# A change to a kernel

A Trainium2 kernel in raw Bass for eight cores. Each change is traced through the code before it is run; then its result is given, and at the end why.

## The inputs

From the reference program:

~~~python
D_MODEL = 1024
BATCH = 8
SEQ = 2048
DEPTH = 2
SG_WIDTH = D_MODEL // 2
SG_CHUNK = 128
SG_GROUPS = 4
CV_WIDTH = D_MODEL // 2
CV_KERNEL = 31
HEAD_DIM = 64
N_Q_HEADS = D_MODEL // 2 // HEAD_DIM
N_KV_HEADS = N_Q_HEADS // 4
Q_WIDTH = N_Q_HEADS * HEAD_DIM
KV_WIDTH = N_KV_HEADS * HEAD_DIM
WINDOW = 128
ROPE_THETA = 10000.0
SC_WIDTH = D_MODEL // 2
SC_KERNEL = 3
N_BRANCH = 4
BRANCH_WIDTH = D_MODEL // 2
D_FF = -(-8 * D_MODEL // (3 * 256)) * 256
EPS = 1e-6
_PROJ_WIDTHS = (2 * SG_WIDTH, 2 * CV_WIDTH, Q_WIDTH, KV_WIDTH, KV_WIDTH, 3 * SC_WIDTH, N_BRANCH * D_MODEL)
PROJ_WIDTH = sum(_PROJ_WIDTHS)
PROJ_SPLITS = tuple(sum(_PROJ_WIDTHS[:i + 1]) for i in range(len(_PROJ_WIDTHS) - 1))
kernel_name = "hybrid_gated_four_mixer_block"
def setup_inputs(seed: int = 0) -> dict:
    key = jax.random.key(seed)
    ks = jax.random.split(key, 24)
    f32 = jnp.float32
    nrm = lambda k, shape, scale: jax.random.normal(k, shape, f32) * scale
    gain = lambda k, shape: 1.0 + 0.02 * jax.random.normal(k, shape, f32)
    return {
        "x": nrm(ks[0], (BATCH, SEQ, D_MODEL), 1.0),
        "norm_mix": gain(ks[1], (DEPTH, D_MODEL)),
        "w_in": nrm(ks[2], (DEPTH, D_MODEL, PROJ_WIDTH), D_MODEL ** -0.5),
        "sg_ln_g": gain(ks[3], (DEPTH, SG_WIDTH)),
        "sg_ln_b": nrm(ks[4], (DEPTH, SG_WIDTH), 0.02),
        "sg_w": nrm(ks[5], (DEPTH, SG_GROUPS, SG_CHUNK, SG_CHUNK), SG_CHUNK ** -0.5),
        "sg_b": 1.0 + nrm(ks[6], (DEPTH, SG_GROUPS, SG_CHUNK), 0.1),
        "cv_w": nrm(ks[7], (DEPTH, CV_KERNEL, CV_WIDTH), CV_KERNEL ** -0.5),
        "cv_b": nrm(ks[8], (DEPTH, CV_WIDTH), 0.02),
        "cv_ln_g": gain(ks[9], (DEPTH, CV_WIDTH)),
        "cv_ln_b": nrm(ks[10], (DEPTH, CV_WIDTH), 0.02),
        "attn_sinks": nrm(ks[11], (DEPTH, N_Q_HEADS), 1.0),
        "sc_w": nrm(ks[12], (DEPTH, SC_KERNEL, SC_WIDTH), SC_KERNEL ** -0.5),
        "w_branch": nrm(ks[13], (DEPTH, N_BRANCH, BRANCH_WIDTH, D_MODEL), BRANCH_WIDTH ** -0.5),
        "w_out": nrm(ks[14], (DEPTH, D_MODEL, D_MODEL), 0.5 * D_MODEL ** -0.5),
        "norm_ffn": gain(ks[15], (DEPTH, D_MODEL)),
        "w_gate_up": nrm(ks[16], (DEPTH, D_MODEL, 2 * D_FF), D_MODEL ** -0.5),
        "w_down": nrm(ks[17], (DEPTH, D_FF, D_MODEL), D_FF ** -0.5),
        "norm_final": gain(ks[18], (D_MODEL,)),
    }
~~~

## The kernel

This version passes the check below. Parts that the changes do not touch are left out, as marked.

~~~python
import collections
import contextlib
import itertools
import numpy as np
import concourse.bass as bass
import concourse.mybir as mybir
from concourse.bass_utils import run_bass_kernel_spmd
F32 = mybir.dt.float32
BF16 = mybir.dt.bfloat16
AF = mybir.ActivationFunctionType
ALU = mybir.AluOpType
AX = mybir.AxisListType
D = 1024
S = 2048
NB = 512
HT = 1024
# ... lines 17 to 59 left out
def _host_layout(inp, layers):
# ... lines 61 to 63 left out
    for l in layers:
# ... lines 65 to 79 left out
        for g in range(11):
            cols = []
            for fch in (2 * g, 2 * g + 1):
                cols += list(range(fch * 128, (fch + 1) * 128)) + list(range(DFF + fch * 128, DFF + (fch + 1) * 128))
            gu.append(_rows(inp["w_gate_up"][l][:, cols]).reshape(128, 4096))
# ... lines 85 to 153 left out
        self.at = {}
# ... lines 155 to 163 left out
        self.at[event] = self.count[name]
        return self.sem(event[0]), n
    def done(self, *event):
        return self.step(1, event)
    def landed(self, *event):
        return self.step(16, event)
    def ev(self, *event):
        return self.sem(event[0]), 1 if self.known is None else self.known[event]
# ... lines 172 to 181 left out
        before = self.free[i]
# ... lines 183 to 187 left out
    def at(self, key):
        return 0 if self.known is None else self.known[key]
# ... lines 190 to 200 left out
    for H in range(NP):
# ... lines 202 to 255 left out
def _program(nc, known):
    st = contextlib.ExitStack()
    L = Ledger(nc, st, known and known[0])
    done, landed, ev = L.done, L.landed, L.ev
# ... lines 260 to 292 left out
        at = top[0]
# ... lines 294 to 314 left out
    XCUR = room(32768)
# ... lines 316 to 332 left out
    centred = [view(XCUR + 8192 + c * 2048, (NB,), F32) for c in range(4)]
    V = view(room(2304), (9, 128), BF16)
    YC = room(8192)
    yC = view(YC, (4, HT), BF16)
# ... lines 337 to 347 left out
    FA = [view(room(2048), (NB,), F32) for _ in range(4)]
# ... lines 349 to 355 left out
    fa = Ring(4, places and places["fa"])
# ... lines 357 to 359 left out
    rings = {"banks": banks, "fa": fa, "fd": fd, "hb": hb, "qt": qt}
# ... lines 361 to 371 left out
    def cols(b):
        return slice(b * NB, (b + 1) * NB)
# ... lines 374 to 391 left out
    FIN = ((6, 7), (4, 5), (0, 1), (2, 3))
    AHEAD = (-4, 0, 0, -4)
    def pe_program():
# ... lines 395 to 404 left out
        def xr(H, b):
            return lambda k: XN[H % 2][:, k, cols(b)]
# ... lines 407 to 432 left out
        def glu(H, c, b, ready=None):
# ... lines 434 to 436 left out
            for k in range(8):
                if ready is not None:
                    pe.wait_ge(*ev("n1_x", H, ready, k))
                ins = pe.matmul(bank(g), lhsT=w[:, o + k * 256 + 128:o + k * 256 + 256], rhs=XN[H % 2][:, k, cols(b)], start=k == 0, stop=k == 7)
# ... lines 441 to 466 left out
        def short(H, c, b, between=()):
# ... lines 468 to 572 left out
        def merge(H, j, b, ni):
            y, ready = ((yA, ("mix_y", H, 3, b)), (yD, ("sc_y", H, 3, b)), (yC, ("cl_y", H, b, 3)))[ni]
# ... lines 575 to 584 left out
            dense(bank(p), w, 384, ni * 128, lambda k: y[:, k, cols(b)], 4).then_inc(*done("mg_b", H, j, b, ni))
# ... lines 586 to 590 left out
        def last_branch(H, j, b):
# ... lines 592 to 595 left out
            dense(bank(p), weight(H, "bc")[:, j * 512:(j + 1) * 512], 128, 0, lambda k: yAt[:, k, cols(b)], 4).then_inc(*done("ml_b", H, j, b))
# ... lines 597 to 599 left out
        def output(H, j, b):
# ... lines 601 to 606 left out
            dense(bank(p), weight(H, "o%d" % (j // 4)), 512, j % 4 * 128, lambda k: mergedT[:, k, cols(b)]).then_inc(*done("wo_mm", H, j, b))
# ... lines 608 to 613 left out
        def up(H, f, b, ready=False):
# ... lines 615 to 619 left out
            for k in range(8):
                if ready:
                    pe.wait_ge(*ev("n2_x", H, b, k))
                ins = pe.matmul(bank(g), lhsT=w[:, k * 512 + o:k * 512 + o + 128], rhs=XN[H % 2][:, k, cols(b)], start=k == 0, stop=k == 7)
# ... lines 624 to 637 left out
        def channel_norm_mean(H, b):
            p = take(("cl_1", H, b), ("cl_mean", H, b))
# ... lines 640 to 643 left out
            dense(bank(p), onesb, 0, 0, lambda c: yC[:, c, cols(b)], 4).then_inc(*done("cl_1", H, b))
        def channel_norm_square(H, b):
            p = take(("cl_2", H, b), ("cl_var", H, b))
# ... lines 647 to 649 left out
            pe.matmul(bank(p), lhsT=onesb, rhs=HB[hb.at(("cl", H, b, 3))], start=False, stop=True).then_inc(*done("cl_2", H, b))
# ... lines 651 to 819 left out
        for H in range(NP):
# ... lines 821 to 826 left out
    def act_program():
# ... lines 828 to 833 left out
        def fresh(key, freed):
            i, before = fa.take(key, freed)
            if before is not None:
                ac.wait_ge(*ev(*before))
            return FA[i]
# ... lines 839 to 864 left out
        def n2_square(H, b, k):
# ... lines 866 to 868 left out
            ac.activation(out=s, in_=xcur[:, k, cols(b)], func=AF.Square).then_inc(*done("n2_sq", H, b, k))
# ... lines 870 to 872 left out
        def glu(H, c, b):
            tables(EXPS, GELUS, SILUS)
            ac.wait_ge(*ev("glu_g", H, c, b))
            s = fresh(("glu", H, c, b), ("glu_y", H, c, b))
            ac.activation(out=s, in_=bank(banks.at(("glu_g", H, c, b))), func=AF.Tanh, scale=0.5).then_inc(*done("glu_s", H, c, b))
        def conv_out(c, b):
            ac.wait_ge(*ev("cv_mm", b))
            ac.activation(out=yC[:, c, cols(b)], in_=bank(banks.at(("cv", c, b))), func=AF.Identity,
                          bias=smalls[0][:, SM_CVB + c:SM_CVB + c + 1], scale=0.5).then_inc(*done("cv_y", c, b))
        def conv_done(H, c):
            ac.wait_ge(*ev("tap", H, c, 30))
            ac.activation(out=yC[:, c, :], in_=cacc[c % 2], func=AF.Identity,
                          bias=sm_of(H)[:, SM_CVB + c:SM_CVB + c + 1], scale=0.5).then_inc(*done("conv_y", H, c))
        def short_copy(H, c, b):
            ac.wait_ge(*ev("sc_c", H, c, b))
            cg = fresh(("sc_cg", H, c, b), ("sc_pr", H, c, b))
            ac.copy(out=cg, in_=bank(banks.at(("sc_c", H, c, b)))).then_inc(*done("sc_cg", H, c, b))
        def short_tap(H, c, b):
            ac.wait_ge(*ev("sc_pr", H, c, b))
            a = fresh(("sc_ac", H, c, b), ("sc_y", H, c, b))
            ac.activation(out=a, in_=pr[b][:, 2:2 + NB], func=AF.Identity,
                          scale=sm_of(H)[:, SM_SCW + c * 3 + 2:SM_SCW + c * 3 + 3]).then_inc(*done("sc_ac", H, c, b))
        def short(H, c, b):
            short_copy(H, c, b)
            short_tap(H, c, b)
        def key(H, b):
            ac.wait_ge(*ev("k_mm", H, b))
            s = fresh_half(("k", H, b), ("k_rot", H, b))
            ac.copy(out=s, in_=bank(banks.at(("k", H, b)))).then_inc(*done("k_b", H, b))
        def query(H, i):
            ac.wait_ge(*ev("q_mm", H, i))
            s = fresh_half(("q", H, i), ("q_rot", H, i))
            ac.copy(out=s, in_=bank(banks.at(("q", H, i)))).then_inc(*done("q_b", H, i))
        def values(H, b):
            if b == 0:
                ac.wait_ge(*ev("vp_0", H))
            if b == 1 and not first(H):
                ac.wait_ge(*ev("v_old", H))
            ac.wait_ge(*ev("v_mm", H, b))
            p = bank(banks.at(("v", H, b)), (4, 128))
            ac.copy(out=V[:, 1 + b * 4:5 + b * 4, :], in_=p)
            ac.copy(out=VP[0][0:64, 1 + b * 4:5 + b * 4, :], in_=p[0:64])
            ac.copy(out=VP[1][64:128, 1 + b * 4:5 + b * 4, :], in_=p[64:128]).then_inc(*done("v_cp", H, b))
        def gate_u(H, i):
            if i == 0 and H:
                for j in (6, 7):
                    ac.wait_ge(*ev("xst%d" % j, H - 1, 1))
            tables(GELUS)
            ac.wait_ge(*ev("u_mm", H, i))
            ac.activation(out=uT[:, i // 2, cols(i % 2)], in_=bank(banks.at(("u", H, i))), func=AF.Gelu).then_inc(*done("u_y", H, i))
        def gate_v(H, ti):
            tables(GELUS)
            ac.wait_ge(*ev("gv_mm", H, ti))
            s = fresh(("gv", H, ti), ("gv_v", H, ti))
            ac.activation(out=s, in_=bank(banks.at(("gv", H, ti))), func=AF.Gelu).then_inc(*done("gv_g", H, ti))
        def gate_scale(H, ti):
            if ti == 0 and H:
                for j in (4, 5):
                    ac.wait_ge(*ev("xst%d" % j, H - 1, 1))
            ac.wait_ge(*ev("gv_n", H, ti))
            ac.activation(out=vhat[:, ti, :], in_=FA[fa.at(("gv", H, ti))], func=AF.Identity, bias=gst[:, ti, 10:11],
                          scale=gst[:, ti, 9:10]).then_inc(*done("gv_v", H, ti))
        def channel_square(H, b, c):
            freed = ("cl_d", H, b, max(c, 1)) if c < 2 else (("cl_a", H, b) if c == 2 else ("cl_2", H, b))
            ac.wait_ge(*(ev("conv_y", H, c) if H else ev("cv_y", c, b)))
            s = fresh_half(("cl", H, b, c), freed)
            ac.activation(out=s, in_=yC[:, c, cols(b)], func=AF.Square).then_inc(*done("cl_sq", H, b, c))
        def channel_mean(H, b):
            ac.wait_ge(*ev("cl_1", H, b))
            m = fresh(("cl", H, b), ("cl_c", H, b, 3))
            ac.activation(out=m, in_=bank(banks.at(("cl_1", H, b))), func=AF.Identity, scale=1.0 / 512).then_inc(*done("cl_mean", H, b))
        def channel_root(H, b):
            ac.wait_ge(*ev("cl_var", H, b))
            inverse_root("cl", H, b, rs[b], rs[b], 1.0)
        def channel_out(H, b):
            tables(SILUS)
            for c in range(4):
                ac.wait_ge(*ev("cl_ct", H, b, c))
                ac.activation(out=yC[:, c, cols(b)], in_=FD[fd.at(("cl", H, b, c))] if H else centred[c], func=AF.Silu,
                              bias=sm_of(H)[:, SM_CVLB + c:SM_CVLB + c + 1],
                              scale=sm_of(H)[:, SM_CVG + c:SM_CVG + c + 1]).then_inc(*done("cl_y", H, b, c))
        def soft(H, t, e):
            tables(EXPS, LOGEXP)
            a = ast[:, t % 6, :]
            nk, lo = att_shape(H, t, e)
            p = bank(banks.at(("att_s", H, t, e)), (2, nk))
            if e == 0:
                if t >= 4:
                    ac.wait_ge(*ev("att_t", H, t - 4))
                ac.wait_ge(*ev("att_m", H, t))
            for q in range(2):
                g = e * 2 + q
                ins = ac.activation(out=PU[t % 4][:, q, e, lo:lo + nk], in_=p[:, q, :], func=AF.Exp, bias=a[:, 4 + g:5 + g], scale=0.125,
                                    accum_out=a[:, 8 + g:9 + g])
            ins.then_inc(*done("att_x", H, t, e))
            if e == 1:
                ac.wait_ge(*ev("att_k", H, t))
                ac.activation(out=a[:, 16:20], in_=a[:, 12:16], func=AF.Exp).then_inc(*done("att_e", H, t))
        def turned(H, t):
            s0 = 2 if lone(H, t) else 0
            ac.wait_ge(*ev("att_t", H, t))
            ac.copy(out=PT[t % 4][:, s0:6, :], in_=bank(banks.at(("att_t", H, t)), (6, 128), BF16)[:, s0:6, :]).then_inc(*done("att_pt", H, t))
        def attended(H, t):
            n, hh = divmod(t, 2)
            ac.wait_ge(*ev("att_o", H, t))
            ac.copy(out=yAt[:, hh * 2:hh * 2 + 2, n * 128:(n + 1) * 128].rearrange("p g (e t) -> p e g t", e=2),
                    in_=bank(banks.at(("att_o", H, t)), (2, 2, 64))).then_inc(*done("att_y", H, t))
        def merge(H, j, b, ni):
            tables(EXPS, GELUS, SILUS)
            ac.wait_ge(*ev("mg_g", H, j, b, ni))
            s = fresh(("mg", H, j, b, ni), ("mg_m", H, j, b, ni))
            ac.activation(out=s, in_=bank(banks.at(("mg_g", H, j, b, ni))), func=AF.Tanh, scale=0.5).then_inc(*done("mg_s", H, j, b, ni))
        def merge_last(H, j, b):
            tables(EXPS, GELUS, SILUS)
            ac.wait_ge(*ev("ml_g", H, j, b))
            s = fresh(("ml", H, j, b), ("ml_m", H, j, b))
            ac.activation(out=s, in_=bank(banks.at(("ml_g", H, j, b))), func=AF.Tanh, scale=0.5).then_inc(*done("ml_s", H, j, b))
        def up(H, f, b):
            tables(SILUS)
            ac.wait_ge(*ev("up_g", H, f, b))
            s = fresh(("up", H, f, b), ("up_y", H, f, b))
            ac.activation(out=s, in_=bank(banks.at(("up_g", H, f, b))), func=AF.Silu).then_inc(*done("up_s", H, f, b))
        def ny_square(H, i, j):
            if H == 2:
                n, c0, at = NB, i * NB, i * NB
                freed = ("yp_d", H, i, max(j, 1)) if j < 6 else (("yp_a", H, i) if j == 6 else ("ny_mm", H, i))
            else:
                n, c0 = 256, i * 256
                at = c0 if i == 3 and j >= 4 else i // 2 * NB
# ... lines 1002 to 1010 left out
        def begin():
# ... lines 1012 to 1032 left out
                channel_square(0, 0, c)
            glu(0, 0, 1)
            glu(0, 1, 1)
            channel_mean(0, 0)
            glu(0, 2, 1)
            glu(0, 3, 1)
            short_copy(0, 0, 1)
            channel_root(0, 0)
            channel_out(0, 0)
            short_tap(0, 0, 1)
            key(0, 0)
            values(0, 0)
            key(0, 1)
            values(0, 1)
            short_copy(0, 1, 0)
            short_tap(0, 1, 0)
            for c in range(4):
                conv_out(c, 1)
        def mixers(H):
            if H:
                short_copy(H, 0, 0)
                short_copy(H, 0, 1)
                short_tap(H, 0, 0)
                short_tap(H, 0, 1)
                key(H, 0)
                values(H, 0)
                key(H, 1)
                values(H, 1)
            for i in range(12):
                if 0 <= i + AHEAD[H] < 8:
                    gate_u(H, i + AHEAD[H])
                if i < 8:
                    query(H, i)
                if H == 0 and i > 7:
                    channel_square(0, 1, i - 8)
                if H == 3 and i < 2:
                    ny_root(2, i)
                if H == 0 and i == 3:
                    short(0, 1, 1)
                if H and i in (3, 6):
                    short(H, 1, i // 6)
            for ti in range(8):
                gate_v(H, ti)
                if ti > 1:
                    gate_scale(H, ti - 2)
            gate_scale(H, 6)
            gate_scale(H, 7)
            short(H, 2, 0)
            short(H, 2, 1)
            soft(H, 0, 0)
            soft(H, 0, 1)
            short(H, 3, 0)
            short(H, 3, 1)
            if H == 0:
                channel_mean(0, 1)
            for u, (j, b) in enumerate(units(H)):
# ... lines 1089 to 1094 stand in the diff
                merge(H, j, b, 2)
                if u % 2 == 0 and u:
# ... lines 1097 to 1104 stand in the diff
            more = H + 1 < NP
            merge_last(H, 0, 0)
            merge_last(H, 0, 1)
            attended(H, 14)
            attended(H, 15)
            merge_last(H, 1, 0)
            merge_last(H, 1, 1)
            for k, (j, b) in enumerate(((2, 0), (2, 1), (3, 0), (3, 1))):
                merge_last(H, j, b)
                if more:
                    n1_square(H + 1, 0, 2 * k)
                    n1_square(H + 1, 0, 2 * k + 1)
            for j in range(4, 8):
                merge_last(H, j, 0)
            for j in range(4, 8):
                merge_last(H, j, 1)
                if more and j == 4:
                    n1_root(H + 1, 0)
                elif more:
                    n1_square(H + 1, 1, 2 * j - 10)
                    n1_square(H + 1, 1, 2 * j - 9)
            if more:
                n1_square(H + 1, 1, 6)
                n1_square(H + 1, 1, 7)
                n1_root(H + 1, 1)
            for k in range(8):
                n2_square(H, 0, k)
            if more:
                for j in range(5):
                    n2_square(H, 1, j)
            n2_root(H, 0)
            for j in range(5 if more else 0, 8):
                n2_square(H, 1, j)
            if more:
                glu(H + 1, 0, 0)
                glu(H + 1, 0, 1)
                glu(H + 1, 1, 0)
                n2_root(H, 1)
                glu(H + 1, 1, 1)
                for c in range(2, 4):
                    for b in range(2):
                        glu(H + 1, c, b)
                order = _tap_order()
                taps = 12
                for f in range(22):
                    for b in range(2):
                        up(H, f, b)
                        for c, k in order[taps - _taps_beside(2 * f + b - 1):taps]:
                            if k == 30:
                                conv_done(H + 1, c)
                        taps += _taps_beside(2 * f + b)
            else:
                for b in range(2):
                    for f in range(6):
                        up(H, f, b)
                        if b == 0 and f == 2:
# ... lines 1161 to 1164 left out
        def downs(H):
# ... lines 1166 to 1177 left out
            channel_root(N, 0)
# ... lines 1179 to 1185 left out
            channel_root(N, 1)
# ... lines 1187 to 1211 left out
        for H in range(NP):
# ... lines 1213 to 1218 left out
    def dve_program():
        ve = nc.vector
        tap = [None]
        def fresh(key, freed):
            i, before = fd.take(key, freed)
            if before is not None:
                ve.wait_ge(*ev(*before))
            return FD[i]
        def stt(out, in0, scalar, in1, op0, op1):
            return ve.scalar_tensor_tensor(out=out, in0=in0, scalar=scalar, in1=in1, op0=op0, op1=op1)
        def tt(out, in0, in1, op):
            return ve.tensor_tensor(out=out, in0=in0, in1=in1, op=op)
# ... lines 1231 to 1248 left out
        def diagonals():
# ... lines 1250 to 1252 left out
            tt(diag.rearrange("p k j t -> p (k j) t"), eye, taps, ALU.mult).then_inc(*done("diag"))
        def n1_add(H, b, k):
            s = HB[hb.at(("n1", H, b, k))]
            ve.wait_ge(*ev("n1_sq", H, b, k))
            if k == 1:
                tt(rs[b], HB[hb.at(("n1", H, b, 0))], s, ALU.add).then_inc(*done("n1_d", H, b, 1))
            elif k < 6:
                ve.wait_ge(*ev("n1_d", H, b, k - 1))
                tt(rs[b], rs[b], s, ALU.add).then_inc(*done("n1_d", H, b, k))
            else:
                ve.wait_ge(*ev("n1_d", H, b, k - 1))
                tt(SA[b], rs[b], s, ALU.add).then_inc(*done("n1_a", H, b))
# ... lines 1265 to 1270 left out
        def n2_add(H, b, k):
            s = HB[hb.at(("n2", H, b, k))]
            ve.wait_ge(*ev("n2_sq", H, b, k))
            if k == 1:
                tt(rs[b], HB[hb.at(("n2", H, b, 0))], s, ALU.add).then_inc(*done("n2_d", H, b, 1))
            elif k < 6:
                ve.wait_ge(*ev("n2_d", H, b, k - 1))
                tt(rs[b], rs[b], s, ALU.add).then_inc(*done("n2_d", H, b, k))
            else:
                ve.wait_ge(*ev("n2_d", H, b, k - 1))
                tt(SA[b], rs[b], s, ALU.add).then_inc(*done("n2_a", H, b))
        def n2_scale(H, b, k):
            if k == 0:
                ve.wait_ge(*ev("n2_rs", H, b))
            stt(XN[H % 2][:, k, cols(b)], xcur[:, k, cols(b)], sm_of(H)[:, SM_NFFN + k:SM_NFFN + k + 1], rs[b],
# ... lines 1286 to 1293 left out
        def glu(H, c, b):
            ve.wait_ge(*ev("glu_s", H, c, b))
            ve.wait_ge(*ev("glu_a", H, c, b))
            stt(yglu[:, c, 30 + b * NB:30 + (b + 1) * NB], FA[fa.at(("glu", H, c, b))], 1.0, bank(banks.at(("glu_a", H, c, b))),
# ... lines 1298 to 1360 left out
        def short_mul(H, c, b):
            ve.wait_ge(*ev("sc_h", H, c, b))
            ve.wait_ge(*ev("sc_cg", H, c, b))
            tt(pr[b][:, 2:2 + NB], bank(banks.at(("sc_h", H, c, b))), FA[fa.at(("sc_cg", H, c, b))], ALU.mult).then_inc(*done("sc_pr", H, c, b))
# ... lines 1365 to 1367 left out
        def short_taps(H, c, b):
            ac = FA[fa.at(("sc_ac", H, c, b))]
# ... lines 1370 to 1374 left out
        def short_out(H, c, b):
            ve.wait_ge(*ev("sc_b", H, c, b))
            ve.wait_ge(*ev("sc_u", H, c, b))
            tt(yD[:, c, cols(b)], FA[fa.at(("sc_ac", H, c, b))], bank(banks.at(("sc_b", H, c, b))), ALU.mult).then_inc(*done("sc_y", H, c, b))
# ... lines 1379 to 1384 left out
        def key_a(H, b):
# ... lines 1386 to 1388 left out
            a = fresh(("k_a", H, b), ("k_t", H, b))
            tt(a, bank(banks.at(("k", H, b))), ROPE[min(H, 1)][0][:, cols(b)], ALU.mult).then_inc(*done("k_a", H, b))
        def key_c(H, b):
            ve.wait_ge(*ev("k_rot", H, b))
            c = fresh(("k_c", H, b), ("k_t", H, b))
            tt(c, bank(banks.at(("kr", H, b))), ROPE[min(H, 1)][1][:, cols(b)], ALU.mult).then_inc(*done("k_c", H, b))
# ... lines 1395 to 1403 left out
        def query_a(H, i):
            ve.wait_ge(*ev("q_b", H, i))
            a = fresh(("q_a", H, i), ("q_t", H, i))
            tt(a, bank(banks.at(("q", H, i))), ROPE[min(H, 1)][0][:, cols(i // 4)], ALU.mult).then_inc(*done("q_a", H, i))
        def query_c(H, i):
            ve.wait_ge(*ev("q_rot", H, i))
            c = fresh(("q_c", H, i), ("q_t", H, i))
            tt(c, bank(banks.at(("qr", H, i))), ROPE[min(H, 1)][1][:, cols(i // 4)], ALU.mult).then_inc(*done("q_c", H, i))
# ... lines 1412 to 1421 left out
        def gate_stats(H, ti):
            vg = FA[fa.at(("gv", H, ti))]
# ... lines 1424 to 1429 left out
        def mask(l):
# ... lines 1431 to 1433 left out
            tt(wtril, wtril, mk, ALU.mult).then_inc(*done("wtril", l))
# ... lines 1435 to 1441 left out
        def mix(H, g, b):
# ... lines 1443 to 1445 left out
            gt = fresh(("mix", H, g, b), ("mix_y", H, g, b)).rearrange("p (a b) -> p a b", a=4)
            stt(gt, bank(banks.at(("mix", H, g, b)), (4, 128)), sm_of(H)[:, SM_SGG + g:SM_SGG + g + 1],
                T1[:, g:g + 1, :].to_broadcast([128, 4, 128]), ALU.mult, ALU.add).then_inc(*done("mix_t", H, g, b))
        def soft_max(H, t):
            a = ast[:, t % 6, :]
            hh = t % 2
            if t == 0 and H == 2:
                ve.wait_ge(*ev("const", 1))
            for e in range(2):
                nk, _ = att_shape(H, t, e)
                ve.wait_ge(*ev("att_s", H, t, e))
                ins = ve.tensor_reduce(out=a[:, 2 * e:2 * e + 2], in_=bank(banks.at(("att_s", H, t, e)), (2, nk)), axis=AX.X, op=ALU.max)
            ins.then_inc(*done("att_r", H, t))
            ve.wait_ge(*ev("att_r", H, t))
            stt(a[:, 4:8], a[:, 0:4], -0.125, nsinks[H // 2][:, hh * 4:hh * 4 + 4], ALU.mult, ALU.min).then_inc(*done("att_m", H, t))
            ve.wait_ge(*ev("att_m", H, t))
            tt(a[:, 12:16], a[:, 4:8], sm_of(H)[:, SM_SINK + hh * 4:SM_SINK + hh * 4 + 4], ALU.add).then_inc(*done("att_k", H, t))
        def soft_scale(H, t):
            a = ast[:, t % 6, :]
            pu = PU[t % 4]
            ve.wait_ge(*ev("att_e", H, t))
            tt(a[:, 20:24], a[:, 8:12], a[:, 16:20], ALU.add).then_inc(*done("att_d", H, t))
            ve.wait_ge(*ev("att_d", H, t))
            ve.reciprocal(out=a[:, 24:28], in_=a[:, 20:24]).then_inc(*done("att_i", H, t))
            ve.wait_ge(*ev("att_i", H, t))
            if lone(H, t):
                for q in range(2):
                    ve.memset(pu[:, q, 1, 0:64], 0.0)
            for g in range(4):
                nk, lo = att_shape(H, t, g // 2)
                p = pu[:, g % 2, g // 2, lo:lo + nk]
                ins = ve.tensor_scalar(out=p, in0=p, scalar1=a[:, 24 + g:25 + g], scalar2=None, op0=ALU.mult)
            ins.then_inc(*done("att_p", H, t))
        def merge(H, j, b, ni):
            if ni == 0 and b == 0 and H and j < 4:
                ve.wait_ge(*ev("xst%d" % j, H - 1, 1))
            s = FA[fa.at(("mg", H, j, b, ni))]
            p = bank(banks.at(("mg_b", H, j, b, ni)))
            ve.wait_ge(*ev("mg_s", H, j, b, ni))
            ve.wait_ge(*ev("mg_b", H, j, b, ni))
            m = xcur[:, j, cols(b)] if ni == 0 else fresh(("mg", H, j, b, ni), ("mg_x", H, j, b, ni))
            stt(m, s, 1.0, p, ALU.add, ALU.mult).then_inc(*done("mg_m", H, j, b, ni))
        def merge_last(H, j, b):
            ve.wait_ge(*ev("ml_s", H, j, b))
            ve.wait_ge(*ev("ml_b", H, j, b))
            m = fresh(("ml", H, j, b), ("ml_x", H, j, b))
            stt(m, FA[fa.at(("ml", H, j, b))], 1.0, bank(banks.at(("ml_b", H, j, b))), ALU.add, ALU.mult).then_inc(*done("ml_m", H, j, b))
        def output(H, j, b):
            ve.wait_ge(*(ev("xd%d" % j, H) if b and j >= 4 else ev("xc%d" % j, H)))
            ve.wait_ge(*ev("wo_mm", H, j, b))
            stt(xcur[:, j, cols(b)], bank(banks.at(("wo", H, j, b))), 0.5, xcur[:, j, cols(b)], ALU.mult, ALU.add).then_inc(*done("wo_x", H, j, b))
        def up(H, f, b):
            ve.wait_ge(*ev("up_s", H, f, b))
            ve.wait_ge(*ev("up_u", H, f, b))
            tt(gT[:, f, cols(b)], bank(banks.at(("up_u", H, f, b))), FA[fa.at(("up", H, f, b))], ALU.mult).then_inc(*done("up_y", H, f, b))
        def down(H, j, c0, n=NB):
            ve.wait_ge(*ev("dn_mm", H, j, c0))
            x = xcur[:, j, c0:c0 + n]
            tt(x, x, bank(banks.at(("dn", H, j, c0)), (n,)), ALU.add).then_inc(*done("dn_x", H, j, c0))
        def channel_sub(H, b, c):
            if H:
# ... lines 1507 to 1516 stand in the diff
            ve.wait_ge(*ev("cl_mean", H, b))
            if H:
                sq = fresh(("cl_m", H, b), ("cl_var", H, b))
            else:
                sq = centred[3]
# ... lines 1522 to 1533 stand in the diff
            for c in range(4):
                ct = FD[fd.at(("cl", H, b, c))] if H else centred[c]
                tt(ct, ct, rs[b], ALU.mult).then_inc(*done("cl_ct", H, b, c))
        def final(H, i, c0, n, j):
            r = rs[i] if H == 2 else rs[i // 2][:, i % 2 * 256:i % 2 * 256 + 256]
            x = xcur[:, j, c0:c0 + n]
            ve.wait_ge(*ev("ny_rs", H, i))
            stt(x, x, nfin[:, j:j + 1], r, ALU.mult, ALU.mult).then_inc(*done("fin", H, i, j))
        def ny_add(i, j):
            H = 3
            s = HB[hb.at(("ny", H, i, j))][:, 0:256]
            acc = rs[i // 2][:, i % 2 * 256:i % 2 * 256 + 256]
            ve.wait_ge(*ev("ny_sq", H, i, j))
            if j == 1:
                tt(acc, HB[hb.at(("ny", H, i, 0))][:, 0:256], s, ALU.add).then_inc(*done("ny_d", H, i, 1))
            elif j < 6:
                ve.wait_ge(*ev("ny_d", H, i, j - 1))
                tt(acc, acc, s, ALU.add).then_inc(*done("ny_d", H, i, j))
            else:
                if i >= 2:
                    ve.wait_ge(*ev("ny_mm", H, i - 2))
                ve.wait_ge(*ev("ny_d", H, i, j - 1))
                tt(SA[i % 2][:, 0:256], acc, s, ALU.add).then_inc(*done("ny_a", H, i))
        def final_pair(b, js):
            for j in js:
                final(2, b, b * NB, NB, j)
        def begin():
            setup()
            for i in (0, 2):
                for k in range(8):
                    n1_scale(0, i, k)
            glu_edge(0)
            for c in range(4):
                glu(0, c, 0)
            for k in range(8):
                n1_scale(0, 1, k)
            short(0, 0, 0)
            glu(0, 0, 1)
            glu(0, 1, 1)
            channel_mean(0, 0)
            glu(0, 2, 1)
            glu(0, 3, 1)
            channel_scale(0, 0)
            keep_edge(0)
            constants()
            mask(0)
            short(0, 0, 1)
        def mixers(H):
            if H:
                short_edge(H, 0, 0)
                short_mul(H, 0, 0)
                if not first(H):
                    old_values(H, 0)
                short_keep(H, 0, 0)
                short_edge(H, 0, 1)
                short_taps(H, 0, 0)
                if not first(H):
                    old_values(H, 1)
                short_out(H, 0, 0)
                short_mul(H, 0, 1)
                short_keep(H, 0, 1)
                short_taps(H, 0, 1)
                short_out(H, 0, 1)
            key_a(H, 0)
            key_a(H, 1)
            key_c(H, 0)
            if H == 0:
                for r in range(2):
                    fill_keys(0, r)
# ... lines 1603 to 1610 stand in the diff
                short(0, 1, 0)
                for r in range(2):
                    fill_queries(0, r)
            query_a(H, 0)
            key_put(H, 1)
            for i in range(1, 8):
                query_a(H, i)
                if i > 1:
                    query_put(H, i - 2)
# ... lines 1620 to 1627 stand in the diff
                    short(H, 1, i // 6)
            query_put(H, 6)
            query_c(H, 7)
            gate_stats(H, 0)
            gate_stats(H, 1)
            query_put(H, 7)
            for ti in range(2, 8):
                gate_stats(H, ti)
                if H == 3 and ti in (3, 5):
                    final_pair(ti // 4, FIN[2])
            mix(H, 0, 0)
            mix(H, 1, 0)
            short(H, 2, 0)
            mix(H, 2, 0)
            mix(H, 3, 0)
            mix(H, 0, 1)
            short(H, 2, 1)
            soft_max(H, 0)
            for g in range(1, 4):
                mix(H, g, 1)
            short(H, 3, 0)
            short(H, 3, 1)
            if H == 0:
                channel_mean(0, 1)
            for u, (j, b) in enumerate(units(H)):
                if u:
# ... lines 1654 to 1665 stand in the diff
                for b in range(2):
                    merge_last(H, j, b)
            for k, (j, b) in enumerate(((2, 0), (2, 1), (3, 0), (3, 1))):
                merge_last(H, j, b)
                if more and k:
                    n1_add(H + 1, 0, 2 * k - 1)
                    n1_add(H + 1, 0, 2 * k)
            for j in range(4, 8):
                merge_last(H, j, 0)
            merge_last(H, 4, 1)
            if more:
                for k in range(8):
                    n1_scale(H + 1, 0, k)
            merge_last(H, 5, 1)
            merge_last(H, 6, 1)
            if more:
                n1_add(H + 1, 1, 1)
            merge_last(H, 7, 1)
            if more:
                n1_add(H + 1, 1, 2)
                n1_add(H + 1, 1, 3)
            for j in range(8):
                if more and 1 <= j < 4:
                    n1_add(H + 1, 1, j + 3)
                output(H, j, 0)
                if 1 <= j < 7 and not more:
                    n2_add(H, 0, j)
            if more:
                for k in range(8):
                    if k < 6:
                        n2_add(H, 0, k + 1)
                    n1_scale(H + 1, 1, k)
                    if k % 2:
                        output(H, k // 2, 1)
                for j in range(4, 8):
                    output(H, j, 1)
                glu_edge(H + 1)
                for k in range(1, 7):
                    n2_add(H, 1, k)
                for k in range(8):
                    n2_scale(H, 0, k)
            else:
                for j in range(3):
                    output(H, j, 1)
                for k in range(8):
                    n2_scale(H, 0, k)
                    if k in (3, 7):
                        output(H, 3 + k // 4, 1)
                for j in range(5, 8):
                    output(H, j, 1)
                for k in range(1, 7):
                    n2_add(H, 1, k)
            if more:
                glu(H + 1, 0, 0)
                glu(H + 1, 0, 1)
                conv_start()
# ... lines 1722 to 1749 left out
        def downs(H):
# ... lines 1751 to 1780 left out
            channel_scale(N, 0)
            channel_mean(N, 1)
            down(H, 6, NB)
            channel_scale(N, 1)
# ... lines 1785 to 1821 left out
        for H in range(NP):
# ... lines 1823 to 1828 left out
    def pool_program():
        po = nc.gpsimd
# ... lines 1831 to 1857 left out
        def load(H, name):
            slot, old = plan[(H, name)]
            src = weight_src(H, name)
            if old is not None:
                po.wait_ge(*ev(*_finished(*old)))
            po.dma_start(out=W[slot][:, 0:src.shape[1]], in_=src).then_inc(*landed("w%d" % slot, H, name))
        def load_first():
            src = weight_src(0, "cf0")
            po.dma_start(out=W[0][:, 0:2048], in_=src[:, 0:2048]).then_inc(*landed("w0a"))
            po.wait_ge(*ev("w0a"))
            po.dma_start(out=W[0][:, 2048:4096], in_=src[:, 2048:4096]).then_inc(*landed("w0", 0, "cf0"))
            src = weight_src(0, "cf1")
            po.dma_start(out=W[2][:, 0:2048], in_=src[:, 0:2048]).then_inc(*landed("w2a"))
            po.dma_start(out=W[2][:, 2048:4096], in_=src[:, 2048:4096]).then_inc(*landed("w2", 0, "cf1"))
            po.wait_ge(*ev("x2", 1))
            load(0, "sc0")
            load(0, "kv")
        def load_mask(l):
            if l:
                po.wait_ge(*ev("mix_mm", 2 * l - 1, 3, 1))
            po.dma_start(out=wtril.rearrange("p g t -> p (g t)"), in_=sgw_d[l]).then_inc(*landed("sgw", l))
        def clear_values(H):
            if H:
                po.wait_ge(*ev("dn_mm", H - 1, 7, NB))
            for r in range(2):
                ins = po.memset(VP[r], 0.0)
            ins.then_inc(*done("vp_0", H))
        def old_values(H):
            po.wait_ge(*ev("vp_0", H))
            po.tensor_copy(out=V[:, 0, :], in_=V[:, 8, :]).then_inc(*done("v_old", H))
        def tt(out, in0, in1, op):
            return po.tensor_tensor(out=out, in0=in0, in1=in1, op=op)
        def key_sum(H, b):
            po.wait_ge(*ev("k_c", H, b))
            i, before = qt.take(("k", H, b), ("k_put", H, b, 1) if b == 0 else ("k_keep", H))
            if before is not None:
                po.wait_ge(*ev(*before))
            tt(QT[i], FD[fd.at(("k_a", H, b))], FD[fd.at(("k_c", H, b))], ALU.add).then_inc(*done("k_t", H, b))
        def query_sum(H, j):
            po.wait_ge(*ev("q_c", H, j))
            i, before = qt.take(("q", H, j), ("q_put", H, j, 1))
            if before is not None:
                po.wait_ge(*ev(*before))
            tt(QT[i], FD[fd.at(("q_a", H, j))], FD[fd.at(("q_c", H, j))], ALU.add).then_inc(*done("q_t", H, j))
        def gate_root(H, ti):
            po.wait_ge(*ev("gv_e", H, ti))
            tt(gst[:, ti, 9:10], gst[:, ti, 8:9], mhalf, ALU.pow).then_inc(*done("gv_p", H, ti))
            po.wait_ge(*ev("gv_p", H, ti))
            po.tensor_scalar(out=gst[:, ti, 10:11], in0=gst[:, ti, 6:7], scalar1=gst[:, ti, 9:10], scalar2=-1.0, op0=ALU.mult, op1=ALU.mult).then_inc(
                *done("gv_n", H, ti))
        def mix(H, g, b):
            if g == 0 and b == 0:
                po.wait_ge(*ev("u_y", H, 7))
            po.wait_ge(*ev("mix_t", H, g, b))
            tt(yA[:, g, cols(b)], FD[fd.at(("mix", H, g, b))], uT[:, g, cols(b)], ALU.mult).then_inc(*done("mix_y", H, g, b))
        def merge(H, j, b, ni):
            x = xcur[:, j, cols(b)]
            if ni == 2:
                po.wait_ge(*ev("mg_x", H, j, b, 1))
            po.wait_ge(*ev("mg_m", H, j, b, ni))
            tt(x, x, FD[fd.at(("mg", H, j, b, ni))], ALU.add).then_inc(*done("mg_x", H, j, b, ni))
        def merge_last(H, j, b):
            if j == 0 and b == 0:
                po.wait_ge(*ev("mg_x", H, 7, 1, 2))
            po.wait_ge(*ev("ml_m", H, j, b))
            tt(mergedT[:, j, cols(b)], xcur[:, j, cols(b)], FD[fd.at(("ml", H, j, b))], ALU.add).then_inc(*done("ml_x", H, j, b))
        def channel_add(H, b, c):
            s = HB[hb.at(("cl", H, b, c))]
            po.wait_ge(*ev("cl_sq", H, b, c))
            if c == 1:
                if H:
                    po.wait_ge(*ev("n2_x", H - 1, b, 7))
                tt(rs[b], HB[hb.at(("cl", H, b, 0))], s, ALU.add).then_inc(*done("cl_d", H, b, 1))
# ... lines 1931 to 1936 stand in the diff
            acc = pr[i][:, 0:NB]
            po.wait_ge(*ev("ny_sq", H, i, j))
            if j == 1:
                tt(acc, HB[hb.at(("ny", H, i, 0))], s, ALU.add).then_inc(*done("yp_d", H, i, 1))
            elif j < 6:
                po.wait_ge(*ev("yp_d", H, i, j - 1))
                tt(acc, acc, s, ALU.add).then_inc(*done("yp_d", H, i, j))
            else:
                po.wait_ge(*ev("cl_2", H + 1, i))
                po.wait_ge(*ev("yp_d", H, i, j - 1))
                tt(SA[i], acc, s, ALU.add).then_inc(*done("yp_a", H, i))
        def begin():
            load_first()
            load_mask(0)
            clear_values(0)
            for c in (1, 2):
                channel_add(0, 0, c)
            load(0, "q")
            load(0, "u")
        def mixers(H):
            if H:
                load(H, "q")
                if H == 3:
                    for b in range(2):
                        ny_add(b, 6)
                clear_values(H)
                if not first(H):
                    old_values(H)
                load(H, "sc1")
            else:
                load(H, "sc1")
            key_sum(H, 0)
            key_sum(H, 1)
            load(H, "gv")
            for i in range(6):
                query_sum(H, i)
            load(H, "sc2")
            query_sum(H, 6)
            load(H, "g0")
            query_sum(H, 7)
            if H == 0:
                for c in (1, 2):
                    channel_add(0, 1, c)
            load(H, "sc3")
            gate_root(H, 0)
            for ti in range(1, 8):
                gate_root(H, ti)
            load(H, "b0")
            for g in range(4):
                mix(H, g, 0)
            mix(H, 0, 1)
            load(H, "g1")
# ... lines 1989 to 1994 stand in the diff
                    load(H, ("g2", "g3", "g4", "g5", "g6", "g7", "gc0", "gc1")[j])
                merge(H, j, b, 2)
                if H == 1 and j == 6 and b == 0:
                    load_mask(1)
                if j % 2 and b:
                    load(H, ("b2", "b3", "bc", "o0")[j // 2])
        def tail(H):
            for j in range(4):
                for b in range(2):
                    merge_last(H, j, b)
            load(H, "o1")
            for b in range(2):
                for j in range(4, 8):
                    merge_last(H, j, b)
            if H + 1 < NP:
                load(H + 1, "cf1")
                load(H + 1, "cf0")
                for i in range(11):
                    load(H, "gu%d" % i)
            else:
                for i in (1, 0) + tuple(range(2, 11)):
                    load(H, "gu%d" % i)
            for i in range(4):
                load(H, "d%d" % i)
        def downs(H):
            N = H + 1
            load(H, "d4")
            for c in (1, 2):
                channel_add(N, 0, c)
            load(H, "d5")
            for c in (1, 2):
                channel_add(N, 1, c)
            load(H, "d6")
            load(H, "d7")
            load(N, "sc0")
            if H == 2:
                for j in range(1, 5):
                    for b in range(2):
                        ny_add(b, j)
            load(N, "kv")
            if H == 2:
                for b in range(2):
                    ny_add(b, 5)
            load(N, "u")
        begin()
        for H in range(NP):
            mixers(H)
            tail(H)
            if H + 1 < NP:
                downs(H)
            else:
                for j in range(4, 8):
                    load(H, "d%d" % j)
    def sp_program():
        sp = nc.sync
# ... lines 2050 to 2111 left out
        for H in range(NP):
            if H == 3:
                for js in FIN:
# ... lines 2115 to 2168 left out
~~~

## The check

Each version is built for the chip and then run in the instruction-level simulator with its race detector on. The run must end, and the outputs must be finite and agree with the reference within bounds. A version can fail by a data race, a semaphore race, a deadlock, NaN or inf, wrong values, a read of memory that it has not written, or a refusal by the build. The simulator fills memory that was never written with NaN and refuses most reads of bytes that still belong to an earlier tile.

## Change 1, to the kernel above

~~~diff
--- before.py
+++ after.py
@@ -1089,6 +1089,8 @@
                 if u:
                     soft(H, u, 0)
                 merge(H, j, b, 0)
+                if H == 0 and u == 0:
+                    channel_root(0, 1)
                 if u:
                     soft(H, u, 1)
                 merge(H, j, b, 1)
@@ -1097,8 +1099,6 @@
                     attended(H, u - 2)
                     attended(H, u - 1)
                 turned(H, u)
-                if H == 0 and u == 0:
-                    channel_root(0, 1)
                 if H == 0 and u == 1:
                     channel_out(0, 1)
         def tail(H):
@@ -1507,10 +1507,8 @@
                 ct = fresh(("cl", H, b, c), ("cl_y", H, b, c))
             else:
                 ct = centred[c]
-                if b:
-                    ve.wait_ge(*ev("cl_y", 0, 0, c))
                 if c == 3:
-                    ve.wait_ge(*ev("cl_var", 0, b))
+                    ve.wait_ge(*ev("cl_var", 0, 0))
             tt(ct, yC[:, c, cols(b)], FA[fa.at(("cl", H, b))], ALU.subtract).then_inc(*done("cl_c", H, b, c))
         def channel_mean(H, b):
             mean = FA[fa.at(("cl", H, b))]
@@ -1522,12 +1520,13 @@
                 if b:
                     ve.wait_ge(*ev("cl_y", 0, 0, 3))
             tt(sq, mean, mean, ALU.mult).then_inc(*done("cl_m", H, b))
-            for c in range(3):
+            for c in range(3 if H or b == 0 else 0):
                 channel_sub(H, b, c)
             ve.wait_ge(*ev("cl_2", H, b))
             ve.wait_ge(*ev("cl_m", H, b))
             stt(rs[b], bank(banks.at(("cl_2", H, b))), 1.0 / 512, sq, ALU.mult, ALU.subtract).then_inc(*done("cl_var", H, b))
-            channel_sub(H, b, 3)
+            if H or b == 0:
+                channel_sub(H, b, 3)
         def channel_scale(H, b):
             ve.wait_ge(*ev("cl_rs", H, b))
             ve.wait_ge(*ev("cl_c", H, b, 3))
@@ -1603,8 +1602,6 @@
                 key_c(0, 1)
                 offsets(0)
             key_put(H, 0)
-            if H == 3:
-                final_pair(0, FIN[0])
             if H:
                 key_c(H, 1)
             if H == 0:
@@ -1620,8 +1617,8 @@
                 query_c(H, i - 1)
                 if H == 0 and i == 3:
                     short(0, 1, 1)
-                if H == 3 and i == 1:
-                    final_pair(1, FIN[0])
+                if H == 3 and i in (1, 2):
+                    final_pair(i - 1, FIN[0])
                 if H == 3 and i in (4, 5):
                     final_pair(i - 4, FIN[1])
                 if H and i in (3, 6):
@@ -1654,12 +1651,12 @@
                     soft_max(H, u)
                 merge(H, j, b, 0)
                 soft_scale(H, u)
+                if H == 0 and u == 1:
+                    channel_scale(0, 1)
                 if H == 3 and 0 < u < 3:
                     final_pair(u - 1, FIN[3])
                 merge(H, j, b, 1)
                 merge(H, j, b, 2)
-                if H == 0 and u == 0:
-                    channel_scale(0, 1)
         def tail(H):
             more = H + 1 < NP
             for j in range(2):
@@ -1931,6 +1928,13 @@
             else:
                 po.wait_ge(*ev("cl_d", H, b, 1))
                 tt(SA[b], rs[b], s, ALU.add).then_inc(*done("cl_a", H, b))
+        def channel_sub(c):
+            if c == 0:
+                po.wait_ge(*ev("cl_mean", 0, 1))
+            if c == 3:
+                po.wait_ge(*ev("cl_var", 0, 1))
+            po.wait_ge(*ev("cl_y", 0, 0, c))
+            tt(centred[c], yC[:, c, cols(1)], FA[fa.at(("cl", 0, 1))], ALU.subtract).then_inc(*done("cl_c", 0, 1, c))
         def ny_add(i, j):
             H = 2
             s = HB[hb.at(("ny", H, i, j))]
@@ -1989,6 +1993,9 @@
             for g in range(1, 4):
                 mix(H, g, 1)
             load(H, "b1")
+            if H == 0:
+                for c in range(4):
+                    channel_sub(c)
             for j, b in units(H):
                 merge(H, j, b, 1)
                 if b == 1:
~~~

### Trace

1. The diff, in order.
- ACT `mixers`: `channel_root(0, 1)` moves from after `turned(H, 0)` to between `merge(…, 0)` and `soft(H, u, 1)` of unit 0. It touches rs[1], event cl_var and the root's event.
- DVE `channel_sub`: the waits on cl_y for b = 1 go, and the cl_var wait names b = 0 only.
- DVE `channel_mean`: for H = 0, b = 1 it no longer calls `channel_sub`. It still writes centred[3] (as sq) and rs[1].
- DVE in H = 3: `final_pair(0, FIN[0])` moves into the query loop at i = 1, and `final_pair(1, FIN[0])` moves to i = 2.
- DVE units: `channel_scale(0, 1)` moves from the end of u = 0 to after `soft_scale` of u = 1.
- Pool: a new `channel_sub(c)` writes centred[c] from yC and FA, and increments cl_c (0, 1, c).
- Pool `mixers(0)`: four such calls stand before the units loop.

2. ACT root move. The root waits on `ev("cl_var", H, b)`, which DVE raises in `channel_mean(0, 1)`, issued before its own units loop. That needs cl_2 from PE and cl_mean from ACT, and ACT issues `channel_mean(0, 1)` before unit 0. Could DVE need something later from ACT first? `channel_mean` waits on cl_mean, cl_y (0, 0, 3), cl_2 and cl_m. The cl_y event comes from `channel_out(0, 0)` in `begin`. The move makes no cycle in the printed lines.

3. DVE edits to `channel_sub`. It is now reached with H = 0 only for b = 0, so the c = 3 wait on `ev("cl_var", 0, 0)` has the same value as before for that trip. The cl_y waits belonged to b = 1, and Pool has `po.wait_ge(*ev("cl_y", 0, 0, c))` for each c instead.

4. Data hazards of the Pool subtraction.
- centred[0..2]: the old contents were read by ACT's `channel_out(0, 0)`, and the cl_y wait covers that read.
- centred[3]: DVE uses it as sq and reads it last in the instruction that raises cl_var (0, 1). Pool waits on that at c = 3, so the overwrite is ordered.
- Mean tile: Pool waits on cl_mean (0, 1). DVE's read of the mean precedes cl_var, and Pool's last read is c = 3, so releasing on cl_c (0, 1, 3) would cover both readers.
- yC for b = 1: ACT's conv_out and squares precede its `channel_mean(0, 1)` on one queue. PE's cl_1 consumes the squares' sources before cl_mean.

5. Legality. Pool operands are centred[c] (F32, SBUF), yC (BF16, SBUF) and FA (F32, SBUF), each over 512 columns. No PSUM is involved, and the Trainium skill's ban on GpSimd touching PSUM is therefore not met. No space is added.

6. The semaphore of cl_c. Is it still counted rightly now that two engines raise it? `done("cl_c", 0, 1, c)` runs `step(1, event)`, whose printed end is `self.at[event] = self.count[name]` and `return self.sem(event[0]), n`. `ev` returns `self.sem(event[0])` with `self.known[event]`. The semaphore is chosen by "cl_c" alone, and no engine is passed. Lines 155 to 163 are left out, so that `name` equals event[0] is read from the pairing of count with the semaphore. The threshold is thus the running count in the order in which the Python text makes the events.

7. The numbers. DVE's program makes all its events in one go: (0, 0, 0..3) give 1 to 4. For H = 1, 2 and 3 both b are done in `channel_mean`, 8 events each, so DVE ends at 28. Pool's program is a separate function. If it is traced after DVE, as the definitions stand, its events (0, 1, 0..3) get 29, 30, 31 and 32. In the earlier code all came from DVE, and (0, 1, 3) was 8.

8. What the machine has when (0, 1, 3) is needed. DVE has raised 4 in block 0, and Pool raises 4 more: the semaphore reads 8. `channel_scale(0, 1)` has `ve.wait_ge(*ev("cl_c", H, b, 3))`, that is cl_c >= 32. The next DVE increments are those of H = 1, made in `downs(0)`, after this wait on the same queue. Nothing else raises the value past 8.

9. Is some instruction stuck even earlier? ACT took the mean by `fresh(("cl", H, b), ("cl_c", H, b, 3))` from the four-slot ring FA. Unit 0 takes three more slots for its mg tiles, so by the printed takes ACT's `merge` of unit 1 comes back to that slot and waits on cl_c >= 32. `inverse_root` is left out and could take a slot too, which would only bring this sooner. DVE's merge of unit 1 then waits on mg_s, and Pool's on mg_m. Either way DVE never gets to `downs(0)`.

10. Could another tracing order rescue it? With Pool traced before DVE, Pool's events are 1 to 4 and DVE's (0, 0, 0..3) are 5 to 8. Then `channel_scale(0, 0)` waits for 8 with 4 raised, while Pool waits on cl_y (0, 0, 0), which comes from that scale. That is a cycle as well. A count kept apart per engine would escape, but `sem(event[0])` leaves no place for one under the same name. The printed names agree: DVE's ny_d and Pool's yp_d are kept apart, as are ny_a and yp_a.

11. Could it be a semaphore race instead? Pool's increments follow cl_y (0, 0, c), which follows cl_c (0, 0, 3). DVE's next increments come only in `downs`. The increments are ordered one after another, so the sum is definite, and what fails is the threshold.

12. Remaining hunks. The `final_pair` moves keep the fin order: (2, 0) with FIN[0], then (2, 1) with FIN[0], then FIN[1] at i = 4 and 5. ACT issues `ny_root(2, i)` at i = 0 and 1 after `query(H, i)`, and these DVE pieces now come later than before, so their ny_rs waits are met. `channel_scale(0, 1)` at u = 1 stands before ACT's `channel_out(0, 1)` needs cl_ct at the end of u = 1. The centred area covers xcur rows j = 2 and 3. The order of `units` is left out, so when they are overwritten is not settled here.

13. Weighing. The data ordering of the new Pool code holds, but the shared cl_c counter gives (0, 1, 3) a threshold that cannot be reached where it is waited for. This holds on every schedule and is met in block 0, before any output. The forecast is a hang in the units loop of block 0, with ACT, DVE and Pool waiting on one another. The remaining doubt is the left-out body of `step`.

Verdict before the run: it deadlocks (chance of passing: 8 in 100).

### Result

The version deadlocked.

~~~text
DeadlockException: Deadlock detected!
simulate(): machine quiescent with 5 timeline(s) still parked — deadlock:
  Core 0: DVE waits for ACT, ACT waits for DVE.
  Core 0: DVE is stuck at I-19147 (EventSemaphore, just before kernel.py:1228): s_mg_s (Sem160) is 3 and must be >= 4. ACT I-15408 (Activation, kernel.py:984) would add 1, but comes 1 instruction after I-15407, where ACT is stuck; 188 more instructions would add to it.
  Core 0: ACT is stuck at I-15407 (EventSemaphore, just before kernel.py:984): s_cl_c (Sem196) is 8 and must be >= 32. DVE I-20231 (TensorTensor, kernel.py:1230) would add 1, but comes 1084 instructions after I-19147, where DVE is stuck; 23 more instructions would add to it.
  Core 0: PE is stuck at I-2031 (EventSemaphore, just before kernel.py:547): s_att_p (Sem158) is 1 and must be >= 2. DVE I-19160 (TensorScalarPtr, kernel.py:1477) would add 1, but comes 13 instructions after I-19147, where DVE is stuck; 62 more instructions would add to it.
  Core 0: SP is stuck at I-25696 (EventSemaphore, just before kernel.py:2096): s_att_s (Sem152) is 4 and must be >= 32. PE I-2038 (Matmult, kernel.py:539) would add 1, but comes 7 instructions after I-2031, where PE is stuck; 123 more instructions would add to it.
  Core 0: PL is stuck at I-24558 (EventSemaphore, just before kernel.py:1886): s_mg_m (Sem161) is 3 and must be >= 5. DVE I-19149 (TensorScalarPtr, kernel.py:1228) would add 1, but comes 2 instructions after I-19147, where DVE is stuck; 188 more instructions would add to it.
~~~

## Trying a fix

Steps 6 to 9 found this: s_cl_c stands at 8, ACT needs 32 and blocks mg_s at 3, which DVE awaits. Pool's subtractions need a counter that only Pool raises. cl_d is one, and both consumers of block 0's second half must name the new events.

~~~diff
--- before.py
+++ after.py
@@ -940,5 +940,5 @@
         def channel_mean(H, b):
             ac.wait_ge(*ev("cl_1", H, b))
-            m = fresh(("cl", H, b), ("cl_c", H, b, 3))
+            m = fresh(("cl", H, b), ("cl_c", H, b, 3) if H or b == 0 else ("cl_d", 0, 1, 5))
             ac.activation(out=m, in_=bank(banks.at(("cl_1", H, b))), func=AF.Identity, scale=1.0 / 512).then_inc(*done("cl_mean", H, b))
         def channel_root(H, b):
@@ -1530,5 +1530,5 @@
         def channel_scale(H, b):
             ve.wait_ge(*ev("cl_rs", H, b))
-            ve.wait_ge(*ev("cl_c", H, b, 3))
+            ve.wait_ge(*(ev("cl_c", H, b, 3) if H or b == 0 else ev("cl_d", 0, 1, 5)))
             for c in range(4):
                 ct = FD[fd.at(("cl", H, b, c))] if H else centred[c]
@@ -1935,5 +1935,5 @@
                 po.wait_ge(*ev("cl_var", 0, 1))
             po.wait_ge(*ev("cl_y", 0, 0, c))
-            tt(centred[c], yC[:, c, cols(1)], FA[fa.at(("cl", 0, 1))], ALU.subtract).then_inc(*done("cl_c", 0, 1, c))
+            tt(centred[c], yC[:, c, cols(1)], FA[fa.at(("cl", 0, 1))], ALU.subtract).then_inc(*done("cl_d", 0, 1, c + 2))
         def ny_add(i, j):
             H = 2
~~~

Pool's cl_d counts become 1 and 2 for the additions, then 3 to 6 for the subtractions, so both waits ask for 6, which Pool reaches before its units. Block 1 continues at 7. cl_c stays DVE's alone, 1 to 4 and then 28 by the end. No semaphore or space is added. The left-out order of the units and a left-out reader of cl_c are the remaining risks, both small. Chance of passing: 87 in 100.

The patched version passed the check.

The run confirms that the new thresholds are reached, and the check found no second fault; the patched version was not run on a chip. The patch cures the fault and gives up nothing of the change: Pool still subtracts, and ACT and DVE wait for Pool's last subtraction, as the data need. Its three hunks were tested only together. No other printed place shows the same slip.

## Why change 1 failed

The rule is that a threshold must be reachable from the increments of its semaphore that can have run when the wait is met, whichever engine raises it. That cl_c has one counter for both engines is read from the printed end of `step` and from `ev`, and the threshold of 32 in the message bears it out. Before change 1 DVE raised all eight block-0 events, so (0, 1, 3) was 8. A chip would hang too (not run): the Trainium skill's page on hangs lists unsatisfiable semaphore waits as a cause.

The trace in hindsight. The forecast was right, and steps 7 to 9 decided it.

Step 13 is false in "with ACT, DVE and Pool waiting on one another": the message's cycle is ACT and DVE alone. Pool waits on DVE, and no parked engine waits on Pool.

Steps 6 and 7 rested on the left-out body of `step` and on a tracing order assumed for Pool after DVE; the message's threshold settles both. Step 7's 24 later DVE events, partly unprinted, are confirmed by I-20231 plus 23 more. Step 9's doubt over `inverse_root` closes: all three tiles of unit 0 were made, so it took no `FA` slot before the stall.

Step 12's `units` order stays unprinted, but the patched version keeps the same order and passed, so the check found no centred row overwritten too soon. Step 10 names the wrong stop for Pool in its other tracing order: Pool would get no further than `key_sum(0, 0)`, which waits on k_c, and DVE issues that only after `channel_scale(0, 0)`. Pool's subtractions come later still, so the version would deadlock there too.

Step 1 misplaces the root slightly: `if u:` skips `soft(H, u, 1)` in unit 0, so the root stands between `merge(H, j, b, 0)` and `merge(H, j, b, 1)`; nothing later rests on this.

To carry over. When work moves to another engine but keeps its event name, check whether the ledger's counter is chosen by name alone, and recount each threshold in tracing order against the increments that can have run when the wait is reached.
